# Two-layer network of state-space and short-convolution mixers with gated feed-forward blocks

A Trainium2 kernel in raw Bass, and a series of changes to it. Each change is traced through the code, then its result is given.

The kernel runs two layers over 512 tokens of width 1024: a state-space mixer in eight groups, then a gated feed-forward block, a short-convolution mixer and a second gated feed-forward block. Sync loads weight units into `w_raw`; Scalar and Vector split each into `w_hi` and `w_lo`, and PE adds three products per tile to keep precision. Within a group, Scalar evicts PSUM banks and computes exponentials and Silu, Vector does the convolution taps, masks, state recurrence and y steps, and PE turns tiles and forms the scan, state and output products. Buffers such as `mask`, `decay` and `feat` are single and are reused by every group, so explicit semaphores with cumulative counts are what order the engines, and also what order one Vector instruction after another.

## The inputs

The reference program's inputs, by name, type and shape:

~~~text
x: float32 [1, 512, 1024]
mix_pre_g: float32 [2, 1024]
mix_post_g: float32 [2, 1024]
ffn_pre_g: float32 [2, 1024]
ffn_post_g: float32 [2, 1024]
ssd_w_in: float32 [1, 1024, 6176]
ssd_conv_w: float32 [1, 4, 4096]
ssd_conv_b: float32 [1, 4096]
ssd_dt_bias: float32 [1, 32]
ssd_A_log: float32 [1, 32]
ssd_D: float32 [1, 32]
ssd_norm_w: float32 [1, 2048]
ssd_w_out: float32 [1, 2048, 1024]
sc_w_in: float32 [1, 1024, 3072]
sc_conv_w: float32 [1, 3, 1024]
sc_w_out: float32 [1, 1024, 1024]
ffn_w_up: float32 [2, 1024, 5632]
ffn_conv_w: float32 [2, 3, 2816]
ffn_conv_b: float32 [2, 2816]
ffn_w_down: float32 [2, 2816, 1024]
~~~

## The kernel

This version passes the check below. Parts that the changes do not touch are left out, as marked.

~~~python
from contextlib import ExitStack
import concourse.bass as bass
from concourse import mybir
F32 = mybir.dt.float32
F32R = mybir.dt.float32r
ALU = mybir.AluOpType
ACT = mybir.ActivationFunctionType
P = 128
EPS = 1e-6
KT = 8
def build(nc, x, mix_pre_g, mix_post_g, ffn_pre_g, ffn_post_g, ssd_w_in, ssd_conv_w, ssd_conv_b,
          ssd_dt_bias, ssd_A_log, ssd_D, ssd_norm_w, ssd_w_out, sc_w_in, sc_conv_w, sc_w_out,
          ffn_w_up, ffn_conv_w, ffn_conv_b, ffn_w_down, out):
    _, T, D = x.shape
    C = T // P
    DT = D // P
    DEPTH = mix_pre_g.shape[0]
    INNER = ssd_norm_w.shape[1]
    IT = INNER // P
    HEADS = ssd_D.shape[1]
    GROUPS = 8
    HG = HEADS // GROUPS
    XG = IT // GROUPS
    HX = HG // XG
    HD = P // HX
    STATE = P
    SSD_CW = ssd_conv_w.shape[1]
    CONV_T = ssd_conv_w.shape[2] // P
    W = sc_conv_w.shape[2]
    WT = W // P
    HIDDEN = ffn_conv_b.shape[1]
    FT = HIDDEN // P
    CW = ffn_conv_w.shape[1]
    LATER = T - P
    EXPS = 3 + XG * HX
    HALF_D = D // 2
    assert (T, D, C, DT, DEPTH, IT, FT, HD, CW, SSD_CW) == (512, 1024, 4, 8, 2, 16, 22, 64, 3, 4)
    def col_ssd_w(tap, t):
        return 0, tap * CONV_T + t
    def col_ssd_b(t):
        return 1, t
    GAINS = CONV_T
    def col_gain(which, layer, k):
        return 1, GAINS + which * DEPTH * DT + layer * DT + k
    NORM_W = GAINS + 2 * DEPTH * DT
    MIX_PRE, FFN_PRE = range(2)
    def col_norm_w(t):
        return 1, NORM_W + t
    def col_ffn_w(layer, tap, t):
        return 2 + layer, tap * FT + t
    def col_ffn_b(layer, t):
        return 2, CW * FT + layer * FT + t
    def col_sc_w(tap, t):
        return 3, CW * FT + tap * WT + t
    PAGES = {
# ... lines 56 to 63 left out
    ROWS = {n: max(at + s.shape[0] for at, s in page) for n, page in PAGES.items()}
    N_PAGE1 = len(PAGES[1])
    N_PARAM = sum(len(page) for page in PAGES.values())
# ... lines 67 to 69 left out
    AT_X, AT_B = INNER, 2 * INNER
    AT_C = AT_B + GROUPS * STATE
    AT_DT = AT_C + GROUPS * STATE
    def tall(src, at):
        return src[:, :, at:at + P], "p (k n) -> p k n"
    def flat(src, k):
        return src[k * P:(k + 1) * P, :], None
    SOURCES = []
# ... lines 78 to 81 left out
    U_OUT = len(SOURCES)
    SOURCES += [flat(ssd_w_out[0], k) for k in range(IT)]
    U_UP, U_DOWN = [0, 0], [0, 0]
    for layer in range(DEPTH):
        if layer == 1:
            U_SC = len(SOURCES)
            SOURCES += [tall(w_sc, part * W + i * P) for i in range(WT) for part in (1, 2, 0)]
            U_SCO = len(SOURCES)
# ... lines 90 to 94 left out
    U_END = len(SOURCES)
    GU = 6
    SLOTS = 5
    def slot(u):
        return u % 3 if u < U_OUT else (u - U_OUT) % SLOTS
    def before(u):
        if u < U_OUT + 3:
            return u - 3 if u >= 3 else None
        return u - SLOTS if u >= U_OUT + SLOTS else None
    class Back:
        def __init__(self, nth, unit, groups, banks, tiles, gain, pre):
            self.nth, self.unit, self.groups, self.banks, self.tiles = nth, unit, groups, banks, tiles
            self.gain, self.pre = gain, pre
            self.end = unit + tiles
    LAST = 4
# ... lines 110 to 115 left out
    UP_BANKS = [(6, 7, 0, 1), (0, 1, 2, 3)]
    SC_BANKS = (2, 3, 4, 5, 6, 7)
    AHEAD = 3
    acs_dram = nc.dram_tensor("acs_dram", [HEADS, T], F32, kind="Internal").ap()
    ctx = ExitStack()
    with ctx:
        def sb(name, shape, dt=F32, stack=ctx):
            return stack.enter_context(nc.sbuf_tensor(name, shape, dt))
        def sem(name):
            return ctx.enter_context(nc.semaphore(name))
        bank = [ctx.enter_context(nc.psum_tensor(f"bank{n}", [P, 512], F32)) for n in range(8)]
# ... lines 127 to 137 left out
        with ExitStack() as ssd:
# ... lines 139 to 141 left out
            pad = sb("pad", [P, 2, SSD_CW - 1 + T], stack=ssd)
            cbm = sb("cbm", [P, T], stack=ssd)
            b_tok = sb("b_tok", [P, LATER], stack=ssd)
            xdt = sb("xdt", [P, C, HG * HD], stack=ssd)
            xdd = sb("xdd", [P, C - 1, HG * HD], stack=ssd)
            prev = sb("prev", [P, C - 1, HG * HD], stack=ssd)
            e_row = sb("e_row", [P, XG, LATER], stack=ssd)
            z_act = sb("z_act", [P, XG, T], stack=ssd)
            square, total = sb("square", [P, 2, T], stack=ssd), sb("total", [P, T], stack=ssd)
            decay, c_decay = sb("decay", [P, HG, C - 1], stack=ssd), sb("c_decay", [P, HG, C - 1], stack=ssd)
            acs_tok, dt_tok = sb("acs_tok", [P, C, HEADS], stack=ssd), sb("dt_tok", [P, C, HEADS], stack=ssd)
            d_col = sb("d_col", [P, IT], stack=ssd)
            with ExitStack() as late:
# ... lines 155 to 188 left out
        h0_hi_done, h0_lo_done = sem("h0_hi_done"), sem("h0_lo_done")
        evicted, seg_done, exps_done, conv_step, silu_done = (
            sem(n) for n in ("evicted", "seg_done", "exps_done", "conv_step", "silu_done"))
        cb_turned, b_tok_done, mask_step, scan_done = (sem(n) for n in ("cb_turned", "b_tok_done", "mask_step", "scan_done"))
        x_tok_turned, xdt_done, states_mm, prev0_done, state_step = (
            sem(n) for n in ("x_tok_turned", "xdt_done", "states_mm", "prev0_done", "state_step"))
        y_mm, y_step, y_hi_done, y_lo_done = (sem(n) for n in ("y_mm", "y_step", "y_hi_done", "y_lo_done"))
        squared, summed, y_sum_mm, q_done = (sem(n) for n in ("squared", "summed", "y_sum_mm", "q_done"))
        proj_done, sq_done, rest_done, root_done, scaled_done, r_post_done, x_done = (
            sem(n) for n in ("proj_done", "sq_done", "rest_done", "root_done", "scaled_done", "r_post_done", "x_done"))
        x_sq_done, x_turned, hi_done, lo_done = (sem(n) for n in ("x_sq_done", "x_turned", "hi_done", "lo_done"))
        pre_root, pre_done, row_mm, row_done, row2_done = (sem(n) for n in ("pre_root", "pre_done", "row_mm", "row_done", "row2_done"))
        gate_in, side_in, acc_done, tap_done, act_done, gated_done, hid_hi_done, hid_lo_done = (
            sem(n) for n in ("gate_in", "side_in", "acc_done", "tap_done", "act_done", "gated_done", "hid_hi_done", "hid_lo_done"))
        def one(page_col):
            return par[:, page_col[0], page_col[1]:page_col[1] + 1]
        HID0 = [0, FT, FT + WT]
        GROUP_BANKS = (6, 7, 0, 1, 0, 1)
        block = ctx.enter_context(nc.Block())
        @block.sync
        def _(sp):
            def load(u):
                src, view = SOURCES[u]
                if u >= 2:
                    sp.wait_ge(w_lo_done, u - 1)
                dst = w_raw[:, u % 2, :]
                sp.dma_start(dst.rearrange(view, n=P) if view else dst, src).then_inc(raw_landed[u % 2], 16)
            def load_gain(b):
                if b.nth == 0:
                    sp.wait_ge(y_lo_done, IT)
                else:
                    sp.wait_ge(scaled_done, 8 * b.nth)
                sp.dma_start(g_row[:], b.gain.partition_broadcast(P)).then_inc(g_landed, 16)
            for c in range(C):
                sp.dma_start(x_tok[:, c, :], x[0, c * P:(c + 1) * P, :]).then_inc(x_landed[c], 16)
            for at, src in PAGES[1]:
                sp.dma_start(pages[at:at + src.shape[0], 1, :], src).then_inc(page1_landed, 16)
            sp.dma_start(wdt_raw[:], w_in[:, :, AT_DT:AT_DT + HEADS]).then_inc(wdt_landed, 16)
            load(0)
# ... lines 228 to 230 left out
            for n in (0, 2, 3):
                for at, src in PAGES[n]:
                    sp.dma_start(pages[at:at + src.shape[0], n, :], src).then_inc(params_landed, 16)
            sp.dma_start(d_b[:], ssd_D[0].partition_broadcast(P)).then_inc(small_landed, 16)
            for g in range(GROUPS):
# ... lines 236 to 275 left out
        def _(act):
            split_at = [0]
            def splits_to(end):
                for u in range(split_at[0], min(end, U_END)):
                    act.wait_ge(raw_landed[u % 2], 16 * (u // 2 + 1))
                    if before(u) is not None:
                        act.wait_ge(unit_done, before(u) + 1)
                    elif u == U_OUT + 3:
                        act.wait_ge(seg_done, GROUPS)
                    elif u == U_OUT + 4:
                        act.wait_ge(scan_done, GROUPS)
                    nc.scalar.activation(w_hi[slot(u)][:], w_raw[:, u % 2, :], ACT.Copy).then_inc(w_hi_done, 1)
                    split_at[0] = u + 1
# ... lines 289 to 298 left out
            for k in range(DT):
                act.wait_ge(xn_turned, k + 1)
                nc.scalar.activation(h_hi[:, k, :], bank[k % 6][:], ACT.Copy, scale=one(col_gain(MIX_PRE, 0, k))).then_inc(h0_hi_done, 1)
                if k == 0:
                    act.wait_ge(wdt_landed, 16)
                    act.wait_ge(wdt_cleared, 2)
                    nc.scalar.activation(wdt_hi[:, :, 0:HEADS], wdt_raw[:], ACT.Copy).then_inc(wdt_split, 1)
                if k == 3:
                    splits_to(1)
# ... lines 308 to 316 left out
            act.wait_ge(dt_act, 1)
            nc.scalar.activation(dt_e[:], dt_e[:], ACT.Exp, scale=-1.0).then_inc(dt_act, 1)
            act.wait_ge(small_landed, 48)
            nc.scalar.activation(a_log_b[:], a_log_b[:], ACT.Exp).then_inc(dt_act, 1)
            act.wait_ge(dt_act, 3)
            nc.scalar.activation(dt_e[:], dt_e[:], ACT.Ln, bias=1.0).then_inc(dt_act, 1)
            splits_to(3)
            act.wait_ge(acs_mm, 1)
# ... lines 325 to 329 left out
            def conv_in(g, f, page_tile):
                act.wait_ge(unit_done, GU * g + f + 1)
                if f >= 2:
                    act.wait_ge(conv_step, 12 * g + (f - 1) * (SSD_CW - 1))
                u = bank[GROUP_BANKS[f]][:]
                nc.scalar.copy(pad[:, f % 2, SSD_CW - 1:], u)
                nc.scalar.activation(feat[:, f, :], u, ACT.Identity, bias=one(col_ssd_b(page_tile)),
                                     scale=one(col_ssd_w(SSD_CW - 1, page_tile))).then_inc(evicted, 1)
                splits_to(GU * g + f + 4)
            def conv_out(g, f):
                act.wait_ge(conv_step, 12 * g + (f + 1) * (SSD_CW - 1))
                nc.scalar.activation(feat[:, f, :], feat[:, f, :], ACT.Silu).then_inc(silu_done, 1)
            def exps(g):
                act.wait_ge(seg_done, g + 1)
                nc.scalar.activation(mask[:], mask[:], ACT.Exp).then_inc(exps_done, 1)
                for j in range(XG):
                    for h in range(HX):
                        rows = slice(h * HD, (h + 1) * HD)
                        nc.scalar.activation(e_row[rows, j, :], acs_b[rows, j * HX + h, P:], ACT.Exp).then_inc(exps_done, 1)
                nc.scalar.activation(decay[:], decay[:], ACT.Exp).then_inc(exps_done, 1)
                nc.scalar.activation(c_decay[:], acs_b[:].rearrange("p h (c l) -> p h c l", l=P)[:, :, 0:C - 1, P - 1],
                                     ACT.Exp).then_inc(exps_done, 1)
            for g in range(GROUPS):
                conv_in(g, 0, CONV_T - 2 * GROUPS + g)
                conv_in(g, 1, CONV_T - GROUPS + g)
# ... lines 355 to 366 left out
                act.wait_ge(cb_turned, 2 * g + 2)
                nc.scalar.copy(b_tok[:], bank[3][:, 0:LATER]).then_inc(b_tok_done, 1)
                conv_out(g, 3)
                act.wait_ge(unit_done, GU * g + 5)
                nc.scalar.activation(z_act[:, 0, :], bank[0][:], ACT.Silu).then_inc(evicted, 1)
                splits_to(GU * g + 4 + 4)
                act.wait_ge(unit_done, GU * g + 6)
                nc.scalar.activation(z_act[:, 1, :], bank[1][:], ACT.Silu).then_inc(evicted, 1)
                act.wait_ge(states_mm, 2 * g + 1)
                nc.scalar.copy(prev[:, 0, :], bank[6][:, 0:HG * HD]).then_inc(prev0_done, 1)
                splits_to(GU * g + 5 + 4)
                for j in range(XG):
                    n = XG * g + j
                    act.wait_ge(y_step, 8 * g + 4 * (j + 1))
                    nc.scalar.activation(y_hi[:, n, :], feat[:, 2 + j, :], ACT.Copy, scale=one(col_norm_w(n))).then_inc(y_hi_done, 1)
                    if n >= 2:
                        act.wait_ge(summed, n)
                    nc.scalar.activation(square[:, n % 2, :], feat[:, 2 + j, :], ACT.Square).then_inc(squared, 1)
            x_sums_so_far = [0]
            def post_sum(b, c, half):
# ... lines 387 to 393 left out
                nc.scalar.activation(r_row[:, half, :], bank[b.banks[c][half]][:], ACT.Square,
                                     accum_out=sums[:, b.nth, at:at + 1]).then_inc(sq_done, 1)
                act.wait_ge(sq_done, 8 * b.nth + at + 1)
                if half == 0:
                    if b.nth == 0 and c == 0:
                        act.wait_ge(q_done, 1)
                    nc.scalar.activation(rest_sum[:, b.nth, c:c + 1], sums[:, b.nth, at:at + 1], ACT.Identity,
                                         bias=q_tok[:, c:c + 1] if b.nth == 0 else eps[:], scale=1.0 / D).then_inc(rest_done, 1)
                else:
                    act.wait_ge(rest_done, C * b.nth + c + 1)
                    nc.scalar.activation(root[:, b.nth, c:c + 1], sums[:, b.nth, at:at + 1], ACT.Sqrt,
                                         bias=rest_sum[:, b.nth, c:c + 1], scale=1.0 / D).then_inc(root_done, 1)
            def pre_sum(b, c):
                act.wait_ge(x_done, 8 * b.nth + 2 * c + 2)
                if x_sums_so_far[0]:
                    act.wait_ge(x_sq_done, x_sums_so_far[0])
                x_sums_so_far[0] += 1
                nc.scalar.activation(r_row[:].rearrange("p a t -> p (a t)"), x_tok[:, c, :], ACT.Square,
                                     accum_out=x_sums[:, b.nth, c:c + 1]).then_inc(x_sq_done, 1)
            def high(b, c):
                for q in range(2):
                    act.wait_ge(x_turned, 8 * b.nth + 2 * c + q + 1)
                    for i in range(4):
                        k = 4 * q + i
                        last = nc.scalar.activation(h_hi[:, k, c * P:(c + 1) * P], bank[b.banks[c][q]][:, i * P:(i + 1) * P],
                                                    ACT.Copy, scale=one(col_gain(*b.pre, k)))
                    last.then_inc(hi_done, 1)
            def boundary(b, first):
# ... lines 422 to 444 left out
                act.wait_ge(x_sq_done, C * (b.nth + 1))
                nc.scalar.activation(r_pre_tok[:, b.nth, :], x_sums[:, b.nth, :], ACT.Sqrt, bias=eps[:], scale=1.0 / D).then_inc(pre_root, 1)
                splits_to(b.end + AHEAD + 2)
                act.wait_ge(row_mm, b.nth + 1)
                nc.scalar.copy(r_row[:, 0, :], bank[b.banks[3][0]][:]).then_inc(row_done, 1)
            def ffn_up(layer, t):
                u, n = U_UP[layer] + 2 * t, HID0[2 * layer] + t
                act.wait_ge(gate_in, n + 1)
                nc.scalar.activation(acc[:], cpad[:, CW - 1:], ACT.Identity, bias=one(col_ffn_b(layer, t)),
                                     scale=one(col_ffn_w(layer, CW - 1, t))).then_inc(acc_done, 1)
                splits_to(u + 4)
                act.wait_ge(tap_done, 2 * n + 2)
                nc.scalar.activation(acc[:], acc[:], ACT.Silu).then_inc(act_done, 1)
                splits_to(u + 5)
                act.wait_ge(gated_done, n + 1)
                nc.scalar.activation(hid_hi[:, t, :], gated[:], ACT.Copy).then_inc(hid_hi_done, 1)
            def sc_in(i):
                u, n = U_SC + 3 * i, HID0[1] + i
                splits_to(u + 4)
                act.wait_ge(gate_in, n + 1)
                nc.scalar.activation(acc[:], cpad[:, CW - 1:], ACT.Copy, scale=one(col_sc_w(CW - 1, i))).then_inc(acc_done, 1)
                splits_to(u + 6)
                act.wait_ge(gated_done, n + 1)
                nc.scalar.activation(hid_hi[:, i, :], gated[:], ACT.Copy).then_inc(hid_hi_done, 1)
            splits_to(U_OUT + SLOTS)
            act.wait_ge(y_sum_mm, 1)
            nc.scalar.activation(q_tok[:], bank[5][:, 0:C], ACT.Copy, bias=EPS * EPS, scale=EPS / INNER).then_inc(q_done, 1)
            nc.scalar.activation(unread[:, 1:2], eps[:], ACT.Sqrt)
            boundary(back[0], True)
# ... lines 474 to 485 left out
        def _(dve):
            split_at = [0]
            def splits_to(end):
                for u in range(split_at[0], min(end, U_END)):
                    dve.wait_ge(w_hi_done, u + 1)
                    nc.vector.tensor_tensor(w_lo[slot(u)][:], w_raw[:, u % 2, :], w_hi[slot(u)][:].bitcast(F32),
                                            ALU.subtract).then_inc(w_lo_done, 1)
                    split_at[0] = u + 1
            for c in range(C):
                dve.wait_ge(r_tok_root, c + 1)
                nc.vector.reciprocal(r_tok[:, c:c + 1], r_tok[:, c:c + 1]).then_inc(r_tok_done, 1)
                dve.wait_ge(r_tok_done, c + 1)
                nc.vector.tensor_scalar(xn_tok[:, c, :], x_tok[:, c, :], r_tok[:, c:c + 1], None, ALU.mult).then_inc(xn_ready, 1)
            dve.wait_ge(par1_done, 1)
            for k in range(DT):
                dve.wait_ge(h0_hi_done, k + 1)
                nc.vector.scalar_tensor_tensor(out=h_lo[:, k, :], in0=bank[k % 6][:], scalar=one(col_gain(MIX_PRE, 0, k)),
                                               in1=h_hi[:, k, :].bitcast(F32), op0=ALU.mult, op1=ALU.subtract).then_inc(h0_lo_done, 1)
                if k == 0:
                    dve.wait_ge(wdt_split, 1)
# ... lines 506 to 513 left out
            nc.vector.tensor_tensor(dt_u[:].rearrange(per_c, c=C), bank[4][:, 0:C * HEADS].rearrange(per_c, c=C),
                                    dt_bias_b[:].unsqueeze(1).to_broadcast([P, C, HEADS]), ALU.add).then_inc(dt_vec, 1)
            nc.vector.memset(pad[:, :, 0:SSD_CW - 1], 0.0).then_inc(pads_done, 1)
            for h in range(HX):
                nc.vector.tensor_copy(d_col[h * HD:(h + 1) * HD, :], d_b[h * HD:(h + 1) * HD, :].rearrange("p (t h) -> p h t", h=HX)[:, h, :])
            dve.wait_ge(dt_act, 4)
            nc.vector.scalar_tensor_tensor(out=dt_tok[:].rearrange("p c h -> p (c h)"), in0=dt_u[:], scalar=0.0, in1=dt_e[:],
                                           op0=ALU.max, op1=ALU.add).then_inc(dt_vec, 1)
            dve.wait_ge(dt_vec, 2)
            nc.vector.scalar_tensor_tensor(out=a_tok[:].rearrange(per_c, c=C), in0=dt_tok[:], scalar=-1.0,
                                           in1=a_log_b[:].unsqueeze(1).to_broadcast([P, C, HEADS]),
                                           op0=ALU.mult, op1=ALU.mult).then_inc(dt_vec, 1)
            splits_to(3)
            dve.wait_ge(acs_mm, 2)
            nc.vector.tensor_copy(acs_tok[:].rearrange("p c h -> p (c h)"), bank[3][:, 0:C * HEADS]).then_inc(acs_tok_done, 1)
            dve.wait_ge(acs_tok_done, 1)
            def segments(g):
                dve.wait_ge(acs_landed, 16 * (g + 1))
                if g:
                    dve.wait_ge(scan_done, g)
                nc.vector.tensor_tensor(decay[:], acs_b[:].rearrange("p h (c l) -> p h c l", l=P)[:, :, 0:C - 1, P - 1],
                                        acs_tok[:, 0:C - 1, g * HG:(g + 1) * HG].rearrange("p c h -> p h c"), ALU.subtract)
                for h in range(HG):
                    for c in range(C):
                        span = slice(c * P, (c + 1) * P)
                        last = nc.vector.tensor_scalar(mask[:, h, span], acs_b[:, h, span], acs_tok[:, c, g * HG + h:g * HG + h + 1],
                                                       0.0, ALU.subtract, ALU.min)
                last.then_inc(seg_done, 1)
            def conv(g, f, page_tile):
                dve.wait_ge(evicted, GU * g + f + 1)
                for tap in range(SSD_CW - 1):
                    if tap:
                        dve.wait_ge(conv_step, 12 * g + 3 * f + tap)
                    nc.vector.scalar_tensor_tensor(out=feat[:, f, :], in0=pad[:, f % 2, tap:tap + T],
                                                   scalar=one(col_ssd_w(tap, page_tile)), in1=feat[:, f, :],
                                                   op0=ALU.mult, op1=ALU.add).then_inc(conv_step, 1)
                splits_to(GU * g + f + 4)
            def by_head(ap):
                return ap.rearrange("p (h e) -> p h e", e=HD)
            for g in range(GROUPS):
                if g:
                    segments(g)
                    splits_to(GU * g + 4)
                conv(g, 0, CONV_T - 2 * GROUPS + g)
                conv(g, 1, CONV_T - GROUPS + g)
                if not g:
                    segments(g)
                conv(g, 2, g * XG)
                conv(g, 3, g * XG + 1)
                dve.wait_ge(cb_turned, 2 * g + 1)
                nc.vector.tensor_tensor(cbm[:].rearrange("p (c l) -> p c l", l=P), bank[2][:].rearrange("p (c l) -> p c l", l=P),
                                        tri[:].unsqueeze(1).to_broadcast([P, C, P]), ALU.mult).then_inc(mask_step, 1)
                dve.wait_ge(mask_step, 2 * g + 1)
                dve.wait_ge(exps_done, EXPS * (g + 1))
                nc.vector.tensor_tensor(mask[:], mask[:], cbm[:].unsqueeze(1).to_broadcast([P, HG, T]), ALU.mult).then_inc(mask_step, 1)
                splits_to(GU * g + 4 + 4)
                for j in range(XG):
                    dve.wait_ge(x_tok_turned, XG * g + j + 1)
                    nc.vector.tensor_tensor(
                        xdt[:, :, j * P:(j + 1) * P].rearrange("p c (h e) -> p c h e", e=HD),
                        bank[4 + j][:].rearrange("p (c h e) -> p c h e", c=C, e=HD),
                        dt_tok[:, :, g * HG + j * HX:g * HG + (j + 1) * HX].unsqueeze(3).to_broadcast([P, C, HX, HD]),
                        ALU.mult).then_inc(xdt_done, 1)
                dve.wait_ge(xdt_done, 3 * g + 2)
                nc.vector.tensor_tensor(
                    xdd[:].rearrange("p c (h e) -> p c h e", e=HD),
                    xdt[:, 0:C - 1, :].rearrange("p c (h e) -> p c h e", e=HD),
                    decay[:].rearrange("p h c -> p c h").unsqueeze(3).to_broadcast([P, C - 1, HG, HD]),
                    ALU.mult).then_inc(xdt_done, 1)
                dve.wait_ge(states_mm, 2 * g + 2)
                dve.wait_ge(prev0_done, g + 1)
                for c in range(1, C - 1):
                    if c > 1:
                        dve.wait_ge(state_step, 4 * g + 2 * (c - 1))
                    nc.vector.tensor_tensor(by_head(prev[:, c, :]), by_head(prev[:, c - 1, :]),
                                            c_decay[:, :, c:c + 1].to_broadcast([P, HG, HD]), ALU.mult).then_inc(state_step, 1)
                    dve.wait_ge(state_step, 4 * g + 2 * (c - 1) + 1)
                    nc.vector.tensor_tensor(prev[:, c, :], prev[:, c, :],
                                            bank[6 + c // 2][:, c % 2 * HG * HD:(c % 2 + 1) * HG * HD], ALU.add).then_inc(state_step, 1)
                splits_to(GU * g + 5 + 4)
                dve.wait_ge(evicted, GU * (g + 1))
                for j in range(XG):
                    at = 8 * g + 4 * j
                    dve.wait_ge(y_mm, XG * g + j + 1)
                    nc.vector.tensor_tensor(e_row[:, j, :], e_row[:, j, :], bank[2 + j][:, P:], ALU.mult).then_inc(y_step, 1)
                    nc.vector.scalar_tensor_tensor(out=feat[:, 2 + j, :], in0=feat[:, 2 + j, :],
                                                   scalar=d_col[:, g * XG + j:g * XG + j + 1], in1=bank[4 + j][:],
                                                   op0=ALU.mult, op1=ALU.add).then_inc(y_step, 1)
                    dve.wait_ge(y_step, at + 2)
                    nc.vector.tensor_tensor(feat[:, 2 + j, P:], feat[:, 2 + j, P:], e_row[:, j, :], ALU.add).then_inc(y_step, 1)
                    dve.wait_ge(y_step, at + 3)
                    nc.vector.tensor_tensor(feat[:, 2 + j, :], feat[:, 2 + j, :], z_act[:, j, :], ALU.mult).then_inc(y_step, 1)
                for j in range(XG):
                    n = XG * g + j
                    dve.wait_ge(y_hi_done, n + 1)
                    nc.vector.scalar_tensor_tensor(out=y_lo[:, n, :], in0=feat[:, 2 + j, :],
                                                   scalar=one(col_norm_w(n)), in1=y_hi[:, n, :].bitcast(F32),
                                                   op0=ALU.mult, op1=ALU.subtract).then_inc(y_lo_done, 1)
            def scale(b, c, half):
                at = 8 * b.nth + 2 * c + half
                cols = slice(half * HALF_D, (half + 1) * HALF_D)
                if c == 0 and half == 0:
                    dve.wait_ge(g_landed, 16 * (b.nth + 1))
                dve.wait_ge(sq_done, at + 1)
                nc.vector.tensor_tensor(scaled[:, c % 2, cols], bank[b.banks[c][half]][:], g_row[:, cols], ALU.mult).then_inc(scaled_done, 1)
            def residual(b, c):
                dve.wait_ge(root_done, C * b.nth + c + 1)
                nc.vector.reciprocal(r_post[:, b.nth, c:c + 1], root[:, b.nth, c:c + 1]).then_inc(r_post_done, 1)
                dve.wait_ge(scaled_done, 8 * b.nth + 2 * c + 2)
                dve.wait_ge(r_post_done, C * b.nth + c + 1)
                for half in range(2):
                    cols = slice(half * HALF_D, (half + 1) * HALF_D)
                    nc.vector.scalar_tensor_tensor(out=x_tok[:, c, cols], in0=scaled[:, c % 2, cols], scalar=r_post[:, b.nth, c:c + 1],
                                                   in1=x_tok[:, c, cols], op0=ALU.mult, op1=ALU.add).then_inc(x_done, 1)
            def low(b, c):
                for q in range(2):
                    dve.wait_ge(hi_done, 8 * b.nth + 2 * c + q + 1)
                    for i in range(4):
                        k, cols = 4 * q + i, slice(c * P, (c + 1) * P)
                        last = nc.vector.scalar_tensor_tensor(out=h_lo[:, k, cols], in0=bank[b.banks[c][q]][:, i * P:(i + 1) * P],
                                                              scalar=one(col_gain(*b.pre, k)), in1=h_hi[:, k, cols].bitcast(F32),
                                                              op0=ALU.mult, op1=ALU.subtract)
                    last.then_inc(lo_done, 1)
            def boundary(b):
# ... lines 638 to 663 left out
                dve.wait_ge(row_done, b.nth + 1)
            def taps(n, cols):
                dve.wait_ge(acc_done, n + 1)
                for tap in range(CW - 1):
                    if tap:
                        dve.wait_ge(tap_done, 2 * n + tap)
                    nc.vector.scalar_tensor_tensor(out=acc[:], in0=cpad[:, tap:tap + T], scalar=one(cols(tap)), in1=acc[:],
                                                   op0=ALU.mult, op1=ALU.add).then_inc(tap_done, 1)
            def low_hidden(n, t):
                dve.wait_ge(hid_hi_done, n + 1)
                nc.vector.tensor_tensor(hid_lo[:, t, :], gated[:], hid_hi[:, t, :].bitcast(F32), ALU.subtract).then_inc(hid_lo_done, 1)
            sides = [0]
            def ffn_up(layer, t):
                u, n = U_UP[layer] + 2 * t, HID0[2 * layer] + t
                banks = [UP_BANKS[layer][2 * (t % 2) + half] for half in range(2)]
                dve.wait_ge(unit_done, u + 1)
                nc.vector.tensor_tensor(cpad[:, CW - 1:], bank[banks[0]][:], r_row[:, 0, :], ALU.mult).then_inc(gate_in, 1)
                splits_to(u + 4)
                taps(n, lambda tap: col_ffn_w(layer, tap, t))
                dve.wait_ge(unit_done, u + 2)
                nc.vector.tensor_tensor(side[:], bank[banks[1]][:], r_row[:, 0, :], ALU.mult).then_inc(side_in, 1)
                sides[0] += 1
                splits_to(u + 5)
                dve.wait_ge(side_in, sides[0])
                dve.wait_ge(act_done, HID0[layer] + t + 1 if layer == 0 else FT + t + 1)
                nc.vector.tensor_tensor(gated[:], side[:], acc[:], ALU.mult).then_inc(gated_done, 1)
                low_hidden(n, t)
            def sc_in(i):
                u, n = U_SC + 3 * i, HID0[1] + i
                banks = [SC_BANKS[3 * (i % 2) + part] for part in range(3)]
                dve.wait_ge(unit_done, u + 1)
                nc.vector.tensor_tensor(side[:], bank[banks[0]][:], r_row[:, 1, :], ALU.mult).then_inc(side_in, 1)
                sides[0] += 1
                splits_to(u + 4)
                dve.wait_ge(side_in, sides[0])
                dve.wait_ge(unit_done, u + 2)
                nc.vector.tensor_tensor(cpad[:, CW - 1:], side[:], bank[banks[1]][:], ALU.mult).then_inc(gate_in, 1)
                splits_to(u + 5)
                taps(n, lambda tap: col_sc_w(tap, i))
                dve.wait_ge(unit_done, u + 3)
                nc.vector.tensor_tensor(side[:], bank[banks[2]][:], r_row[:, 0, :], ALU.mult).then_inc(side_in, 1)
                sides[0] += 1
                splits_to(u + 6)
                dve.wait_ge(side_in, sides[0])
                dve.wait_ge(tap_done, 2 * n + 2)
                nc.vector.tensor_tensor(gated[:], side[:], acc[:], ALU.mult).then_inc(gated_done, 1)
                low_hidden(n, i)
            def clear_pad(n):
                nc.vector.memset(cpad[:, 0:CW - 1], 0.0).then_inc(pads_done, 1)
                dve.wait_ge(pads_done, n)
            boundary(back[0])
# ... lines 715 to 718 left out
            clear_pad(3)
            nc.vector.tensor_tensor(r_row[:, 1, :], r_row[:, 0, :], r_row[:, 0, :], ALU.mult).then_inc(row2_done, 1)
            dve.wait_ge(row2_done, 1)
            for i in range(WT):
# ... lines 723 to 729 left out
        def _(pe):
            def three(dst, wh, wl, xh, xl, start, stop):
                nc.tensor.matmul(dst, wh, xh, start=start, stop=False)
                nc.tensor.matmul(dst, wl, xh, start=False, stop=False)
                return nc.tensor.matmul(dst, wh, xl, start=False, stop=stop)
            def keep_warm(n, spare):
                for _ in range(n):
                    nc.tensor.matmul(bank[spare][:, 0:P], tri[:], ident[:], start=True, stop=True)
            def unit(u, dst, behind={}):
                pe.wait_ge(w_lo_done, u + 1)
                hi, lo = w_hi[slot(u)], w_lo[slot(u)]
                for k in range(KT):
                    cols = slice(k * P, (k + 1) * P)
                    last = three(dst, hi[:, cols], lo[:, cols], h_hi[:, k, :], h_lo[:, k, :], k == 0, k == KT - 1)
                    if k in behind:
                        behind[k]()
                last.then_inc(unit_done, 1)
            def half_unit(u, b, dst, part):
                if part == 0:
                    pe.wait_ge(w_lo_done, u + 1)
                hi, lo = w_hi[slot(u)], w_lo[slot(u)]
                span = slice(2 * part * P, 2 * (part + 1) * P)
                for k in range(KT):
                    if u == b.end and k % 4 == 0:
                        pe.wait_ge(lo_done, 8 * b.nth + 4 * part + 2 + k // 4 + 1)
                    cols = slice(k * P, (k + 1) * P)
                    last = three(dst[:, span], hi[:, cols], lo[:, cols], h_hi[:, k, span], h_lo[:, k, span], k == 0, k == KT - 1)
                if part:
                    last.then_inc(unit_done, 1)
            def turn(b, c):
                for q in range(2):
                    pe.wait_ge(x_done, 8 * b.nth + 2 * c + q + 1)
                    for i in range(4):
                        k = 4 * q + i
                        last = nc.tensor.transpose(bank[b.banks[c][q]][:, i * P:(i + 1) * P], x_tok[:, c, k * P:(k + 1) * P], ident[:])
                    last.then_inc(x_turned, 1)
# ... lines 766 to 796 left out
            def enter(b, banks):
                for n in range(AHEAD):
                    if n == AHEAD - 1:
                        turn(b, 3)
                    half_unit(b.end + n, b, bank[banks[n]], 0)
                for n in range(AHEAD):
                    half_unit(b.end + n, b, bank[banks[n]], 1)
                pe.wait_ge(pre_done, b.nth + 1)
                for c in range(C):
                    last = nc.tensor.transpose(bank[b.banks[3][0]][:, c * P:(c + 1) * P],
                                               r_pre_tok[:, b.nth, c:c + 1].to_broadcast([P, P]), ident[:])
                last.then_inc(row_mm, 1)
            def turn_xn(k, c):
                return nc.tensor.transpose(bank[k % 6][:, c * P:(c + 1) * P], xn_tok[:, c, k * P:(k + 1) * P], ident[:])
# ... lines 811 to 832 left out
            def turn_dt():
                pe.wait_ge(dt_row_done, 1)
                for c in range(C):
                    last = nc.tensor.transpose(bank[4][:, c * HEADS:(c + 1) * HEADS], dt_row[:, c * P:(c + 1) * P], ident[0:HEADS, 0:HEADS])
                last.then_inc(dt_mm, 1)
            def turn_pages():
                pe.wait_ge(params_landed, 16 * (N_PARAM - N_PAGE1))
                for n in (0, 2, 3):
                    last = nc.tensor.transpose(bank[5][:, n * P:n * P + ROWS[n]], pages[0:ROWS[n], n, :], ident[0:ROWS[n], 0:ROWS[n]])
                last.then_inc(pages_turned, 1)
            def turn_acs():
                pe.wait_ge(dt_vec, 3)
                for c in range(C):
                    last = nc.tensor.matmul(bank[2][0:HEADS, c * P:(c + 1) * P], a_tok[:, c * HEADS:(c + 1) * HEADS], tri[:],
                                            start=True, stop=True)
                last.then_inc(acs_mm, 1)
                nc.tensor.matmul(bank[3][:, 0:C * HEADS], tri[:], a_tok[:], start=True, stop=True).then_inc(acs_mm, 1)
            pe.wait_ge(par1_done, 1)
            unit(0, bank[GROUP_BANKS[0]][:], behind={1: turn_dt, 3: turn_pages})
            pe.wait_ge(dt_row_done, 1)
            unit(1, bank[GROUP_BANKS[1]][:], behind={2: turn_acs})
            for g in range(GROUPS):
                u = GU * g
                if g:
                    pe.wait_ge(evicted, GU * g)
                unit(u + 2, bank[GROUP_BANKS[2]][:])
                unit(u + 3, bank[GROUP_BANKS[3]][:])
                pe.wait_ge(silu_done, 4 * g + 2)
                if g == 0:
                    pe.wait_ge(acs_row_done, 1)
# ... lines 863 to 869 left out
                last.then_inc(cb_turned, 1)
                pe.wait_ge(evicted, GU * g + 3)
                unit(u + 4, bank[GROUP_BANKS[4]][:])
                for j in range(XG):
                    pe.wait_ge(silu_done, 4 * g + 3 + j)
                    for c in range(C):
                        last = nc.tensor.transpose(bank[4 + j][:, c * P:(c + 1) * P], feat[:, 2 + j, c * P:(c + 1) * P], ident[:])
# ... lines 877 to 880 left out
                for c in range(C - 1):
                    last = nc.tensor.matmul(bank[6 + c // 2][:, c % 2 * HG * HD:(c % 2 + 1) * HG * HD], b_tok[:, c * P:(c + 1) * P],
                                            xdd[:, c, :], start=True, stop=True)
                    if c:
                        last.then_inc(states_mm, 1)
                pe.wait_ge(mask_step, 2 * g + 2)
                for j in range(XG):
                    for h in range(HX):
                        for c in range(C):
                            cols = slice(j * P + h * HD, j * P + (h + 1) * HD)
                            last = nc.tensor.matmul(bank[4 + j][h * HD:(h + 1) * HD, c * P:(c + 1) * P], xdt[:, c, cols],
                                                    mask[:, j * HX + h, c * P:(c + 1) * P], start=True, stop=True)
                last.then_inc(scan_done, 1)
                pe.wait_ge(prev0_done, g + 1)
                pe.wait_ge(state_step, 4 * (g + 1))
                for j in range(XG):
                    for c in range(1, C):
                        last = nc.tensor.matmul(bank[2 + j][:, c * P:(c + 1) * P], prev[:, c - 1, j * P:(j + 1) * P],
                                                feat[:, 1, c * P:(c + 1) * P], start=True, stop=True)
                    last.then_inc(y_mm, 1)
                if g < GROUPS - 1:
                    unit(u + GU, bank[GROUP_BANKS[0]][:])
                    unit(u + GU + 1, bank[GROUP_BANKS[1]][:])
            def y_landed(k):
                pe.wait_ge(y_lo_done, k + 1)
            def z_taken():
                pe.wait_ge(evicted, GU * GROUPS)
            def y_taken():
                pe.wait_ge(y_step, 8 * (GROUPS - 1) + 6)
            def sum_y():
                pe.wait_ge(summed, IT)
                for c in range(C):
                    nc.tensor.matmul(bank[5][:, c:c + 1], total[:, c * P:(c + 1) * P], ones[:], start=c == 0, stop=False)
                pe.wait_ge(squared, IT)
                for c in range(C):
                    last = nc.tensor.matmul(bank[5][:, c:c + 1], square[:, (IT - 1) % 2, c * P:(c + 1) * P], ones[:],
                                            start=False, stop=c == C - 1)
                last.then_inc(y_sum_mm, 1)
            def q_taken():
                pe.wait_ge(q_done, 1)
            def y_out():
                y_taken()
                sum_y()
            project(back[0], y_hi, y_lo, y_landed, {1: z_taken, 2: y_taken}, {(3, 0): y_out, (3, 1): q_taken})
            def up(layer):
                b = back[2 * layer]
                banks = UP_BANKS[layer]
                enter(b, banks)
                for n in range(AHEAD, 2 * FT):
                    t = n // 2
                    if t >= 2:
                        if n % 2 == 0:
                            pe.wait_ge(gate_in, HID0[2 * layer] + t - 1)
                        else:
                            pe.wait_ge(side_in, (0, FT + 2 * WT)[layer] + t - 1)
                    unit(U_UP[layer] + n, bank[banks[n % 4]][:])
            def hid_landed(first):
                def wait(k):
                    pe.wait_ge(hid_lo_done, first + k + 1)
                return wait
            def taken(gates, sides):
                def wait():
                    pe.wait_ge(gate_in, gates)
                    pe.wait_ge(side_in, sides)
                return wait
# ... lines 946 to 963 left out
_INS = ["x", "mix_pre_g", "mix_post_g", "ffn_pre_g", "ffn_post_g", "ssd_w_in", "ssd_conv_w", "ssd_conv_b", "ssd_dt_bias",
        "ssd_A_log", "ssd_D", "ssd_norm_w", "ssd_w_out", "sc_w_in", "sc_conv_w", "sc_w_out", "ffn_w_up", "ffn_conv_w",
        "ffn_conv_b", "ffn_w_down"]
def kernel(**inputs):
# ... lines 968 to 972 left out
    for name in _INS:
        a = np.ascontiguousarray(inputs[name])
        arrays[f"in_{name}"] = a
        args.append(nc.dram_tensor(f"in_{name}", a.shape, mybir.dt.from_np(a.dtype), kind="ExternalInput").ap())
    args.append(nc.dram_tensor("out_0", inputs["x"].shape, F32, kind="ExternalOutput").ap())
# ... lines 978 to 981 left out
~~~

## The check

Each version is built for the chip and then run in the instruction-level simulator with its race detector on. The run must end, and the outputs must be finite and agree with the reference within bounds. A version can fail by a data race (a PSUM bank conflict among them), a semaphore race, a deadlock, NaN or inf, wrong values, a read of memory that it has not written, or a refusal by the build. The simulator fills memory that was never written with NaN and refuses most reads of bytes that still belong to an earlier tile.

## Change 1, to the kernel above

~~~diff
--- before.py
+++ after.py
@@ -580,6 +580,10 @@
                     xdt[:, 0:C - 1, :].rearrange("p c (h e) -> p c h e", e=HD),
                     decay[:].rearrange("p h c -> p c h").unsqueeze(3).to_broadcast([P, C - 1, HG, HD]),
                     ALU.mult).then_inc(xdt_done, 1)
+                dve.wait_ge(mask_step, 2 * g + 1)
+                dve.wait_ge(exps_done, EXPS * (g + 1))
+                nc.vector.tensor_tensor(mask[:], mask[:], cbm[:].unsqueeze(1).to_broadcast([P, HG, T]), ALU.mult).then_inc(mask_step, 1)
+                splits_to(GU * g + 4 + 4)
                 dve.wait_ge(states_mm, 2 * g + 2)
                 dve.wait_ge(prev0_done, g + 1)
                 for c in range(1, C - 1):
@@ -591,6 +595,8 @@
                     nc.vector.tensor_tensor(prev[:, c, :], prev[:, c, :],
                                             bank[6 + c // 2][:, c % 2 * HG * HD:(c % 2 + 1) * HG * HD], ALU.add).then_inc(state_step, 1)
                 splits_to(GU * g + 5 + 4)
+                if g < GROUPS - 1:
+                    segments(g + 1)
                 dve.wait_ge(evicted, GU * (g + 1))
                 for j in range(XG):
                     at = 8 * g + 4 * j
~~~

The change adds a second multiply of mask by cbm after the xdd product, with its waits and a splits_to, and calls segments(g + 1) before the y steps, beside the existing calls. Two things are to be checked: whether mask is multiplied by cbm once per group before the PE reads it under mask_step, and whether seg_done counts each group once, so that exps(g) sees finished mask and decay.

In group 0 Vector now posts `mask_step` three times: the `cbm` write makes it 1, the first multiply of `mask` makes it 2, and the added multiply makes it 3. PE stands at `pe.wait_ge(mask_step, 2 * g + 2)`, which is 2 here. That count is full when the first multiply ends, so the scan matmuls may read `mask[:, j * HX + h, c * P:(c + 1) * P]` while the added multiply rewrites the same tile in place. The added multiply's own waits, `mask_step` 1 and `exps_done` 7, are already met and order nothing against PE. PE's read races with Vector's write, and `cbm` is applied once or twice depending on timing.

`segments(0)` posts `seg_done` 1, the early `segments(1)` posts 2, and the loop-top `segments(1)` posts 3. `exps(1)` awaits 2, so the loop-top call rewrites `mask` and `decay` under it. This second fault comes later: both `segments(1)` calls first wait for `scan_done` 1, which PE posts after the group-0 scan matmuls.

Verdict: it fails with a data race.

Result: the version failed with a data race.

~~~text
RaceCondition: Single-core race (core 0)
READ(mask) without proper synchronization with prior op WRITE(mask) which is DVE instruction #67, but this READ is only synchronized with DVE instructions through #66.
Prior Instruction I-2494 : DVE TensorTensor wait:S[exps_done]>=7 out=[dt.float32@mask_set:[[2048, 128], [1, 2048]]] in=[dt.float32@mask_set:[[2048, 128], [1, 2048]], dt.float32@cbm_set:[[512, 128], [0, 4], [1, 512]]] op=AluOpType.mult  update:S[mask_step]++1
Current Instruction I-4978 :  PE Matmult wait:S[mask_step]>=2 out=[dt.float32@bank4_set:[[512, 64], [1, 128]]] in=[dt.float32@mask_set:[[2048, 128], [1, 128]], dt.float32@xdt_set:[[1024, 128], [1, 64]]] start_tensor_calc=True stop_tensor_calc=True tile_size=(128, 64) tile_position=(0, 0) 
~~~

## Change 2, to the kernel above

~~~diff
--- before.py
+++ after.py
@@ -32,7 +32,7 @@
     FT = HIDDEN // P
     CW = ffn_conv_w.shape[1]
     LATER = T - P
-    EXPS = 3 + XG * HX
+    EXPS = 4
     HALF_D = D // 2
     assert (T, D, C, DT, DEPTH, IT, FT, HD, CW, SSD_CW) == (512, 1024, 4, 8, 2, 16, 22, 64, 3, 4)
     def col_ssd_w(tap, t):
@@ -145,7 +145,7 @@
             xdt = sb("xdt", [P, C, HG * HD], stack=ssd)
             xdd = sb("xdd", [P, C - 1, HG * HD], stack=ssd)
             prev = sb("prev", [P, C - 1, HG * HD], stack=ssd)
-            e_row = sb("e_row", [P, XG, LATER], stack=ssd)
+            c_exp = sb("c_exp", [P, HG, LATER], stack=ssd)
             z_act = sb("z_act", [P, XG, T], stack=ssd)
             square, total = sb("square", [P, 2, T], stack=ssd), sb("total", [P, T], stack=ssd)
             decay, c_decay = sb("decay", [P, HG, C - 1], stack=ssd), sb("c_decay", [P, HG, C - 1], stack=ssd)
@@ -192,7 +192,7 @@
         cb_turned, b_tok_done, mask_step, scan_done = (sem(n) for n in ("cb_turned", "b_tok_done", "mask_step", "scan_done"))
         x_tok_turned, xdt_done, states_mm, prev0_done, state_step = (
             sem(n) for n in ("x_tok_turned", "xdt_done", "states_mm", "prev0_done", "state_step"))
-        y_mm, y_step, y_hi_done, y_lo_done = (sem(n) for n in ("y_mm", "y_step", "y_hi_done", "y_lo_done"))
+        c_exp_done, y_mm, y_step, y_hi_done, y_lo_done = (sem(n) for n in ("c_exp_done", "y_mm", "y_step", "y_hi_done", "y_lo_done"))
         squared, summed, y_sum_mm, q_done = (sem(n) for n in ("squared", "summed", "y_sum_mm", "q_done"))
         proj_done, sq_done, rest_done, root_done, scaled_done, r_post_done, x_done = (
             sem(n) for n in ("proj_done", "sq_done", "rest_done", "root_done", "scaled_done", "r_post_done", "x_done"))
@@ -342,10 +342,9 @@
             def exps(g):
                 act.wait_ge(seg_done, g + 1)
                 nc.scalar.activation(mask[:], mask[:], ACT.Exp).then_inc(exps_done, 1)
-                for j in range(XG):
-                    for h in range(HX):
-                        rows = slice(h * HD, (h + 1) * HD)
-                        nc.scalar.activation(e_row[rows, j, :], acs_b[rows, j * HX + h, P:], ACT.Exp).then_inc(exps_done, 1)
+                if g:
+                    act.wait_ge(y_mm, g)
+                nc.scalar.activation(c_exp[:], acs_b[:, :, P:], ACT.Exp).then_inc(exps_done, 1)
                 nc.scalar.activation(decay[:], decay[:], ACT.Exp).then_inc(exps_done, 1)
                 nc.scalar.activation(c_decay[:], acs_b[:].rearrange("p h (c l) -> p h c l", l=P)[:, :, 0:C - 1, P - 1],
                                      ACT.Exp).then_inc(exps_done, 1)
@@ -377,7 +376,7 @@
                 splits_to(GU * g + 5 + 4)
                 for j in range(XG):
                     n = XG * g + j
-                    act.wait_ge(y_step, 8 * g + 4 * (j + 1))
+                    act.wait_ge(y_step, 4 * g + 2 * (j + 1))
                     nc.scalar.activation(y_hi[:, n, :], feat[:, 2 + j, :], ACT.Copy, scale=one(col_norm_w(n))).then_inc(y_hi_done, 1)
                     if n >= 2:
                         act.wait_ge(summed, n)
@@ -567,6 +566,9 @@
                 dve.wait_ge(exps_done, EXPS * (g + 1))
                 nc.vector.tensor_tensor(mask[:], mask[:], cbm[:].unsqueeze(1).to_broadcast([P, HG, T]), ALU.mult).then_inc(mask_step, 1)
                 splits_to(GU * g + 4 + 4)
+                dve.wait_ge(silu_done, 4 * g + 2)
+                nc.vector.tensor_tensor(c_exp[:], c_exp[:], feat[:, 1, P:].unsqueeze(1).to_broadcast([P, HG, LATER]),
+                                        ALU.mult).then_inc(c_exp_done, 1)
                 for j in range(XG):
                     dve.wait_ge(x_tok_turned, XG * g + j + 1)
                     nc.vector.tensor_tensor(
@@ -593,15 +595,12 @@
                 splits_to(GU * g + 5 + 4)
                 dve.wait_ge(evicted, GU * (g + 1))
                 for j in range(XG):
-                    at = 8 * g + 4 * j
-                    dve.wait_ge(y_mm, XG * g + j + 1)
-                    nc.vector.tensor_tensor(e_row[:, j, :], e_row[:, j, :], bank[2 + j][:, P:], ALU.mult).then_inc(y_step, 1)
+                    at = 4 * g + 2 * j
+                    dve.wait_ge(y_mm, g + 1)
                     nc.vector.scalar_tensor_tensor(out=feat[:, 2 + j, :], in0=feat[:, 2 + j, :],
                                                    scalar=d_col[:, g * XG + j:g * XG + j + 1], in1=bank[4 + j][:],
                                                    op0=ALU.mult, op1=ALU.add).then_inc(y_step, 1)
-                    dve.wait_ge(y_step, at + 2)
-                    nc.vector.tensor_tensor(feat[:, 2 + j, P:], feat[:, 2 + j, P:], e_row[:, j, :], ALU.add).then_inc(y_step, 1)
-                    dve.wait_ge(y_step, at + 3)
+                    dve.wait_ge(y_step, at + 1)
                     nc.vector.tensor_tensor(feat[:, 2 + j, :], feat[:, 2 + j, :], z_act[:, j, :], ALU.mult).then_inc(y_step, 1)
                 for j in range(XG):
                     n = XG * g + j
@@ -889,15 +888,18 @@
                         for c in range(C):
                             cols = slice(j * P + h * HD, j * P + (h + 1) * HD)
                             last = nc.tensor.matmul(bank[4 + j][h * HD:(h + 1) * HD, c * P:(c + 1) * P], xdt[:, c, cols],
-                                                    mask[:, j * HX + h, c * P:(c + 1) * P], start=True, stop=True)
+                                                    mask[:, j * HX + h, c * P:(c + 1) * P], start=c == 0, stop=False)
                 last.then_inc(scan_done, 1)
+                pe.wait_ge(c_exp_done, g + 1)
                 pe.wait_ge(prev0_done, g + 1)
                 pe.wait_ge(state_step, 4 * (g + 1))
                 for j in range(XG):
-                    for c in range(1, C):
-                        last = nc.tensor.matmul(bank[2 + j][:, c * P:(c + 1) * P], prev[:, c - 1, j * P:(j + 1) * P],
-                                                feat[:, 1, c * P:(c + 1) * P], start=True, stop=True)
-                    last.then_inc(y_mm, 1)
+                    for h in range(HX):
+                        for c in range(1, C):
+                            cols = slice(j * P + h * HD, j * P + (h + 1) * HD)
+                            last = nc.tensor.matmul(bank[4 + j][h * HD:(h + 1) * HD, c * P:(c + 1) * P], prev[:, c - 1, cols],
+                                                    c_exp[:, j * HX + h, (c - 1) * P:c * P], start=False, stop=c == C - 1)
+                last.then_inc(y_mm, 1)
                 if g < GROUPS - 1:
                     unit(u + GU, bank[GROUP_BANKS[0]][:])
                     unit(u + GU + 1, bank[GROUP_BANKS[1]][:])
~~~

The change replaces e_row with c_exp, scaled by feat[:, 1, P:], and accumulates the prev matmuls onto the mask matmuls in bank[4 + j], with fewer y_step and y_mm increments. Two things are to be checked: whether the start flags make each column of bank[4 + j] hold exactly the intended sum, and whether every wait on y_step, y_taken's included, names a count that matches the new increments.

Each scan matmul writes 64 partitions of `bank[4 + j]`, and `start=c == 0` is set on the first of four column blocks. The Trainium skill's PSUM page says such a start clears the written-bits of the whole bank over the quadrants written, so each `h` clears only its own half. Blocks 1 to 3 then overwrite, and the `prev` matmuls with `start=False` add onto them. Block 0 keeps the scan term alone, so every column holds its intended sum.

`y_step` now rises twice per `j`: 4 per group, 32 over eight groups. Vector's `at + 1` and Scalar's `4 * g + 2 * (j + 1)` match that. `y_taken` still names `8 * (GROUPS - 1) + 6`, which is 62, so PE parks there for good.

`y_out` calls `y_taken` before `sum_y`, so `y_sum_mm` stays 0 and Scalar parks at `act.wait_ge(y_sum_mm, 1)` after `splits_to(U_OUT + SLOTS)`. Vector's split of unit `U_OUT + SLOTS` then lacks its `w_hi_done`, and Sync's `load` lacks `w_lo_done`. These four engines all stand still.

Verdict: it deadlocks.

Result: the version deadlocked.

~~~text
DeadlockException: Deadlock detected!
simulate(): machine quiescent with 55 timeline(s) still parked — deadlock:
  core 0 I-11323: parked on SemWait { wait: SyncWait { sync_type: semaphore, id: 96, ant_name: Some("barrier_Pool_Activation_PE_DVE_SP_gather"), wait_mode: sem_ge_imm, wait_value: Some(4), wait_reg: None }, receive_overhead_ns: 8 }
  core 0 I-11346: parked on DeviceAcquire { device: Engine { engine: Activation, component: WAIT_STAGE }, role: OTHER, parts: DeviceParts { mask: 65535, mode: 0 } }
  core 0 I-1189: parked on SemWait { wait: SyncWait { sync_type: semaphore, id: 161, ant_name: Some("y_sum_mm"), wait_mode: sem_ge_imm, wait_value: Some(1), wait_reg: None }, receive_overhead_ns: 8 }
[cut]
~~~

## Change 3, to the kernel above

~~~diff
--- before.py
+++ after.py
@@ -599,9 +599,7 @@
                     nc.vector.scalar_tensor_tensor(out=feat[:, 2 + j, :], in0=feat[:, 2 + j, :],
                                                    scalar=d_col[:, g * XG + j:g * XG + j + 1], in1=bank[4 + j][:],
                                                    op0=ALU.mult, op1=ALU.add).then_inc(y_step, 1)
-                    dve.wait_ge(y_step, at + 2)
-                    nc.vector.tensor_tensor(feat[:, 2 + j, P:], feat[:, 2 + j, P:], e_row[:, j, :], ALU.add).then_inc(y_step, 1)
-                    dve.wait_ge(y_step, at + 3)
+                    dve.wait_ge(y_step, at + 1)
                     nc.vector.tensor_tensor(feat[:, 2 + j, :], feat[:, 2 + j, :], z_act[:, j, :], ALU.mult).then_inc(y_step, 1)
                 for j in range(XG):
                     n = XG * g + j
~~~

The change removes the add of e_row into feat[:, 2 + j, P:] and makes the z_act multiply wait for y_step at at + 1. Two things are to be checked: whether feat[:, 2 + j, P:] holds every term of y when z_act multiplies it, and whether y_step reaches, after the right instructions, each count that its waiters on the three engines name.

For `g` = 0 and `j` = 0, `at` is 0. Vector issues the `e_row` multiply, which posts `y_step` 1, then the `d_col` step, which writes `feat[:, 2, :]` and posts 2. The `z_act` multiply reads `feat[:, 2, :]` behind `dve.wait_ge(y_step, at + 1)`, a wait for 1. The `e_row` multiply alone fills that count, so the `z_act` multiply is not held for the `d_col` write directly ahead of it. The Trainium skill's VectorE page states that the drain between Vector instructions does not make a same-engine read after a write safe. The read of `feat` races with that write. The product `e_row` is also never added, so columns from `P` on lack the term from earlier chunks.

The counts break too. `y_step` rises 3 per `j`, 6 in group 0, while Scalar's `8 * g + 4 * (j + 1)` asks 4 and then 8. Scalar would park at 8 and Vector at `y_hi_done` 2. That stall lies after both `z_act` multiplies, so the race at `j` = 0 is met first.

Verdict: it fails with a data race.

Result: the version failed with a data race.

~~~text
RaceCondition: Single-core race (core 0)
READ(feat) without proper synchronization with prior op WRITE(feat) which is DVE instruction #73, but this READ is only synchronized with DVE instructions through #72.
Prior Instruction I-2506 : DVE TensorScalarPtr out=[dt.float32@feat_set+1024:[[2048, 128], [1, 512]]] in=[dt.float32@feat_set+1024:[[2048, 128], [1, 512]], dt.float32@d_col_set:[[16, 128], [1, 1]], dt.float32@bank4_set:[[512, 128], [1, 512]]] op0=AluOpType.mult reverse0=False op1=AluOpType.add reverse1=False apply_transpose=False is_tensor_scalar_addr=False is_scalar_tensor_tensor=True is_tensor_tensor_scan=False negate_second_output=False  update:S[y_step]++1
[cut]
~~~

## Change 4, to the kernel above

~~~diff
--- before.py
+++ after.py
@@ -591,7 +591,10 @@
                     nc.vector.tensor_tensor(prev[:, c, :], prev[:, c, :],
                                             bank[6 + c // 2][:, c % 2 * HG * HD:(c % 2 + 1) * HG * HD], ALU.add).then_inc(state_step, 1)
                 splits_to(GU * g + 5 + 4)
+                if g < GROUPS - 1:
+                    segments(g + 1)
                 dve.wait_ge(evicted, GU * (g + 1))
+                dve.wait_ge(exps_done, EXPS * (g + 1))
                 for j in range(XG):
                     at = 8 * g + 4 * j
                     dve.wait_ge(y_mm, XG * g + j + 1)
@@ -609,6 +612,8 @@
                     nc.vector.scalar_tensor_tensor(out=y_lo[:, n, :], in0=feat[:, 2 + j, :],
                                                    scalar=one(col_norm_w(n)), in1=y_hi[:, n, :].bitcast(F32),
                                                    op0=ALU.mult, op1=ALU.subtract).then_inc(y_lo_done, 1)
+                if g < GROUPS - 1:
+                    splits_to(GU * (g + 1) + 4)
             def scale(b, c, half):
                 at = 8 * b.nth + 2 * c + half
                 cols = slice(half * HALF_D, (half + 1) * HALF_D)
@@ -677,7 +682,7 @@
                 u, n = U_UP[layer] + 2 * t, HID0[2 * layer] + t
                 banks = [UP_BANKS[layer][2 * (t % 2) + half] for half in range(2)]
                 dve.wait_ge(unit_done, u + 1)
-                nc.vector.tensor_tensor(cpad[:, CW - 1:], bank[banks[0]][:], r_row[:, 0, :], ALU.mult).then_inc(gate_in, 1)
+                nc.vector.tensor_tensor(cpad[:, CW - 1:CW - 1 + T], bank[banks[0]][:], r_row[:, 0, :], ALU.mult).then_inc(gate_in, 1)
                 splits_to(u + 4)
                 taps(n, lambda tap: col_ffn_w(layer, tap, t))
                 dve.wait_ge(unit_done, u + 2)
@@ -697,7 +702,7 @@
                 splits_to(u + 4)
                 dve.wait_ge(side_in, sides[0])
                 dve.wait_ge(unit_done, u + 2)
-                nc.vector.tensor_tensor(cpad[:, CW - 1:], side[:], bank[banks[1]][:], ALU.mult).then_inc(gate_in, 1)
+                nc.vector.tensor_tensor(cpad[:, CW - 1:CW - 1 + T], side[:], bank[banks[1]][:], ALU.mult).then_inc(gate_in, 1)
                 splits_to(u + 5)
                 taps(n, lambda tap: col_sc_w(tap, i))
                 dve.wait_ge(unit_done, u + 3)
~~~

The change calls segments(g + 1) before the y steps, beside the call at the loop's top, adds an exps_done wait and a splits_to, and bounds two cpad writes. Two things are to be checked: whether mask and decay are left alone by segments from the seg_done that releases exps(g + 1) until it finishes, and whether acs_landed and scan_done reach the early call's counts without later Vector work.

In group 0 the early `segments(1)` writes `decay` and `mask` and raises `seg_done` from 1 to 2. `exps(1)` waits for 2, then rewrites `mask` and `decay` in place on Scalar, posting `exps_done` 8 to 14. Vector goes on to the top of group 1 and calls `segments(1)` again, whose first instruction writes `decay`. Before that call the highest `exps_done` count Vector has awaited is `EXPS * (g + 1)` at `g` = 0, which is 7. The added `splits_to(GU * (g + 1) + 4)` awaits `w_hi_done` 10, a split that Scalar posts in `conv_in(1, 0)`, and it covers none of counts 8 to 14. So Vector's second write of `decay` and Scalar's `Exp` into `decay` are unordered: a race. `mask` is exposed too, but `segments` writes it after `decay`.

Both calls name `acs_landed` 32 and `scan_done` 1, so the second call gains no order from them. That call also raises `seg_done` to 3, the count `exps(2)` awaits, before `segments(2)` has run.

Verdict: it fails with a data race.

Result: the version failed with a data race.

~~~text
RaceCondition: Single-core race (core 0)
WRITE(decay) without proper synchronization with prior op WRITE(decay) which is Activation instruction #77, but this WRITE is only synchronized with Activation instructions through #68.
Prior Instruction I-769 : ACT Activation out=[dt.float32@decay_set:[[12, 128], [1, 12]]] in=[dt.float32@decay_set:[[12, 128], [1, 12]], 0, 1, 0] func=ActivationFunctionType.Exp  update:S[exps_done]++1
Current Instruction I-2546 : DVE TensorTensor wait:S[scan_done]>=1 out=[dt.float32@decay_set:[[12, 128], [1, 12]]] in=[dt.float32@acs_b_set+127:[[2048, 128], [512, 4], [128, 3]], dt.float32@acs_tok_set+4:[[128, 128], [1, 4], [32, 3]]] op=AluOpType.subtract 
~~~

## Change 5, to the kernel above

~~~diff
--- before.py
+++ after.py
@@ -551,9 +551,6 @@
             def by_head(ap):
                 return ap.rearrange("p (h e) -> p h e", e=HD)
             for g in range(GROUPS):
-                if g:
-                    segments(g)
-                    splits_to(GU * g + 4)
                 conv(g, 0, CONV_T - 2 * GROUPS + g)
                 conv(g, 1, CONV_T - GROUPS + g)
                 if not g:
@@ -563,10 +560,6 @@
                 dve.wait_ge(cb_turned, 2 * g + 1)
                 nc.vector.tensor_tensor(cbm[:].rearrange("p (c l) -> p c l", l=P), bank[2][:].rearrange("p (c l) -> p c l", l=P),
                                         tri[:].unsqueeze(1).to_broadcast([P, C, P]), ALU.mult).then_inc(mask_step, 1)
-                dve.wait_ge(mask_step, 2 * g + 1)
-                dve.wait_ge(exps_done, EXPS * (g + 1))
-                nc.vector.tensor_tensor(mask[:], mask[:], cbm[:].unsqueeze(1).to_broadcast([P, HG, T]), ALU.mult).then_inc(mask_step, 1)
-                splits_to(GU * g + 4 + 4)
                 for j in range(XG):
                     dve.wait_ge(x_tok_turned, XG * g + j + 1)
                     nc.vector.tensor_tensor(
@@ -575,6 +568,7 @@
                         dt_tok[:, :, g * HG + j * HX:g * HG + (j + 1) * HX].unsqueeze(3).to_broadcast([P, C, HX, HD]),
                         ALU.mult).then_inc(xdt_done, 1)
                 dve.wait_ge(xdt_done, 3 * g + 2)
+                dve.wait_ge(exps_done, EXPS * (g + 1))
                 nc.vector.tensor_tensor(
                     xdd[:].rearrange("p c (h e) -> p c h e", e=HD),
                     xdt[:, 0:C - 1, :].rearrange("p c (h e) -> p c h e", e=HD),
~~~

The change removes the segments(g) call for later groups and the multiply of mask by cbm, with its waits and two splits_to calls, and puts an exps_done wait before the xdd product. Two things are to be checked: whether seg_done reaches the g + 1 that exps(g) awaits in every group, and whether mask_step reaches the PE's 2 * g + 2 with mask already multiplied by cbm.

`segments` is now called only under `if not g:`, so `seg_done` stops at 1. `exps(0)` awaits 1 and runs; `exps(1)` awaits 2 and would never start. That fault belongs to group 1, and group 0 has to finish first.

In group 0 Vector posts `mask_step` once, at the `cbm` write. The second increment sat on the removed multiply, so `mask` also never receives `cbm`. PE posts both `states_mm` counts and then reaches `pe.wait_ge(mask_step, 2 * g + 2)`, a wait for 2 with the count at 1. Its scan matmuls and the `prev` matmuls that post `y_mm` stand behind this wait.

Vector meanwhile has its `exps_done` 7 and `states_mm` 2, runs the state steps, and comes to `dve.wait_ge(y_mm, XG * g + j + 1)`, a wait for 1 with the count at 0. The next `mask_step` increment is the `cbm` write of group 1, later in Vector's own stream. PE waits for Vector's group 1 and Vector waits for PE's group 0: a closed circle.

Verdict: it deadlocks.

Result: the version deadlocked.

~~~text
DeadlockException: Deadlock detected!
simulate(): machine quiescent with 58 timeline(s) still parked — deadlock:
  core 0 I-2503: parked on SemWait { wait: SyncWait { sync_type: semaphore, id: 154, ant_name: Some("y_mm"), wait_mode: sem_ge_imm, wait_value: Some(1), wait_reg: None }, receive_overhead_ns: 7 }
  core 0 I-2504: parked on DeviceAcquire { device: Engine { engine: DVE, component: WAIT_STAGE }, role: OTHER, parts: DeviceParts { mask: 65535, mode: 0 } }
  core 0 I-2506: parked on DeviceAcquire { device: Engine { engine: DVE, component: WAIT_STAGE }, role: OTHER, parts: DeviceParts { mask: 65535, mode: 0 } }
  core 0 I-2508: parked on DeviceAcquire { device: Engine { engine: DVE, component: WAIT_STAGE }, role: OTHER, parts: DeviceParts { mask: 65535, mode: 0 } }
[cut]
~~~
